# A change to a kernel

A Trainium2 kernel in Tile. Each change is traced through the code before it is run; then its result is given, and at the end why.

## The inputs

From the reference program:

~~~python
D_MODEL = 1024
BATCH = 1
SEQ = 2048
DEPTH = 1
N_META = 16
GRID_W = 64
Q_BLOCK = 128
ROPE_THETA = 10000.0
MLA_HEADS = 4
Q_LORA = 256
KV_LORA = 128
NOPE_DIM = 128
ROPE_DIM = 64
V_DIM = 128
QK_DIM = NOPE_DIM + ROPE_DIM
GQA_HEADS = 4
GQA_KV_HEADS = 2
GQA_DIM = 128
AXIAL_HALF = GQA_DIM // 2
MLA_WIDTH = MLA_HEADS * V_DIM
GQA_WIDTH = GQA_HEADS * GQA_DIM
MIX_WIDTH = MLA_WIDTH + GQA_WIDTH
IN_SPLITS = (Q_LORA, KV_LORA, ROPE_DIM, GQA_HEADS * GQA_DIM, GQA_KV_HEADS * GQA_DIM, GQA_KV_HEADS * GQA_DIM)
IN_COLS = sum(IN_SPLITS)
IN_OFFSETS = tuple(int(o) for o in np.cumsum(IN_SPLITS)[:-1])
N_EXPERTS = 32
TOP_K = 4
D_FF = D_MODEL
SWIGLU_LIMIT = 7.0
SWIGLU_ALPHA = 1.702
RMS_EPS = 1e-6
LN_EPS = 1e-5
DEEPNORM_ALPHA = (2.0 * DEPTH) ** 0.25
DEEPNORM_BETA = (8.0 * DEPTH) ** -0.25
kernel_name = 'hymba_mla_axialgqa_moe_deepnorm_encoder'
_drawn_inputs = setup_inputs
def setup_inputs(seed: int = 0) -> dict:
    key = jax.random.key(seed)
    ks = jax.random.split(key, 28)
    f32 = jnp.float32
    def nrm(k, shape, scale):
        return jax.random.normal(k, shape, f32) * scale
    def gain(k, shape):
        return 1.0 + 0.05 * jax.random.normal(k, shape, f32)
    Dp = DEPTH
    return {
        'x': jax.random.normal(ks[0], (BATCH, SEQ, D_MODEL), f32),
        'meta_tokens': nrm(ks[1], (N_META, D_MODEL), 1.0),
        'ln_emb_g': gain(ks[2], (D_MODEL,)),
        'ln_emb_b': nrm(ks[3], (D_MODEL,), 0.02),
        'w_in': nrm(ks[4], (Dp, D_MODEL, IN_COLS), D_MODEL ** -0.5),
        'g_q_a': gain(ks[5], (Dp, Q_LORA)),
        'w_q_b': nrm(ks[6], (Dp, Q_LORA, MLA_HEADS * QK_DIM), Q_LORA ** -0.5),
        'g_kv_a': gain(ks[7], (Dp, KV_LORA)),
        'w_kv_b': nrm(ks[8], (Dp, KV_LORA, MLA_HEADS * (NOPE_DIM + V_DIM)), KV_LORA ** -0.5),
        'g_q_gqa': gain(ks[9], (Dp, GQA_DIM)),
        'g_k_gqa': gain(ks[10], (Dp, GQA_DIM)),
        'g_o_mla': gain(ks[11], (Dp, MLA_WIDTH)),
        'g_o_gqa': gain(ks[12], (Dp, GQA_WIDTH)),
        'w_o': nrm(ks[13], (Dp, MIX_WIDTH, D_MODEL), DEEPNORM_BETA * MIX_WIDTH ** -0.5),
        'ln1_g': gain(ks[14], (Dp, D_MODEL)),
        'ln1_b': nrm(ks[15], (Dp, D_MODEL), 0.02),
        'w_router': nrm(ks[16], (Dp, D_MODEL, N_EXPERTS), D_MODEL ** -0.5),
        'b_router': nrm(ks[17], (Dp, N_EXPERTS), 0.01),
        'w_gate_up': nrm(ks[18], (Dp, N_EXPERTS, D_MODEL, 2 * D_FF), D_MODEL ** -0.5),
        'b_gate_up': nrm(ks[19], (Dp, N_EXPERTS, 2 * D_FF), 0.02),
        'w_down': nrm(ks[20], (Dp, N_EXPERTS, D_FF, D_MODEL), DEEPNORM_BETA * D_FF ** -0.5),
        'b_down': nrm(ks[21], (Dp, N_EXPERTS, D_MODEL), 0.02),
        'ln2_g': gain(ks[22], (Dp, D_MODEL)),
        'ln2_b': nrm(ks[23], (Dp, D_MODEL), 0.02),
    }
def setup_inputs(seed=0):
    import zlib
    import numpy as np
    out = dict(_drawn_inputs(seed))
    spreads = {}
    factors = {'b_router': 3.597, 'b_gate_up': 8.0, 'b_down': 6.418, 'ln2_b': 2.913}
    for name, (base, spread) in spreads.items():
        noise = np.random.default_rng([zlib.crc32(name.encode()), seed]).standard_normal(out[name].shape)
        drawn = base * np.exp(spread * noise) if base else spread * noise
        out[name] = __import__('jax').numpy.asarray(drawn.astype(out[name].dtype))
    for name, factor in factors.items():
        out[name] = (out[name] * factor).astype(out[name].dtype)
    return out
~~~

## The kernel

This version passes the check below. Parts that the changes do not touch are left out, as marked.

~~~python
import math
from contextlib import ExitStack
from functools import partial
from itertools import cycle
import numpy as np
import concourse.bass as bass
import concourse.tile as tile
from concourse import mybir
from concourse.bass import ds
from concourse.masks import make_identity
from concourse._compat import with_exitstack
F32 = mybir.dt.float32
F32R = mybir.dt.float32r
BF16 = mybir.dt.bfloat16
I32 = mybir.dt.int32
U32 = mybir.dt.uint32
AF = mybir.ActivationFunctionType
OP = mybir.AluOpType
AX = mybir.AxisListType
DRAM = bass.MemoryType.DRAM
PSUM = bass.MemoryType.PSUM
D = 1024
S = 2048
NM = 16
L = S + NM
NB = S // 128
H = 4
ROPE = 64
COLS = 1472
NE = 32
ALPHA = 2.0 ** 0.25
RMS_EPS = 1e-6
LN_EPS = 1e-5
# ... lines 34 to 37 left out
MLA_SCALE = 192.0 ** -0.5
GQA_SCALE = 128.0 ** -0.5
SAFE = 60.0
TS = S + 128
OB = 256
# ... lines 43 to 48 stand in the diff
    def cs(pos, dim):
        e = (-np.arange(0, dim, 2, dtype=np.float32) / np.float32(dim)).astype(np.float64)
        inv = np.power(10000.0, e).astype(np.float32)
        a = (pos.astype(np.float32)[:, None] * inv[None, :]).astype(np.float64)
        return np.cos(a).astype(np.float32), np.sin(a).astype(np.float32)
    pos = np.concatenate([np.arange(NM, L), np.arange(NM)])
    row = np.concatenate([np.repeat(np.arange(S // 64), 64), np.full(NM, -1)])
    col = np.concatenate([np.tile(np.arange(64), S // 64), np.arange(NM)])
    c1, s1 = cs(pos, 64)
    cr, sr = cs(row, 64)
    cc, sc = cs(col, 64)
    return np.ascontiguousarray(np.concatenate(
        [c1, c1, -s1, s1, cr, cr, cc, cc, -sr, sr, -sc, sc], axis=1))
class K:
    pass
def bcast(ap, n, parts=128):
    return bass.AP(tensor=ap.tensor, offset=ap.offset, ap=[[0, parts], [1, n]])
def col_view(ap, c):
    return bass.AP(tensor=ap.tensor, offset=ap.offset, ap=[[1, 128], [128, c]])
def setup(k, tc, ctx):
    nc = tc.nc
    k.tc, k.nc = tc, nc
    k.const = ctx.enter_context(tc.tile_pool(name="const", bufs=1))
    k.dram = ctx.enter_context(tc.tile_pool(name="dram", bufs=1, space=DRAM))
# ... lines 73 to 76 left out
    k.h_d = d("h_d", [S, D])
# ... lines 78 to 87 left out
    k.ones = k.const.tile([128, 128], F32, name="ones")
    nc.vector.memset(k.ones, 1.0)
    k.h1_d = d("h1_d", [S + 128, D])
    k.acc_d = d("acc_d", [S + 128, D])
    k.tbl_d = [d(f"tbl{i}", [NE * TS, 2]) for i in range(4)]
    k.ms = k.const.tile([128, NB // 4, 2, 4], F32, name="ms")
    k.flag = k.const.tile([1, 1], I32, name="flag")
    k.gshift = k.const.tile([128, 1], F32, name="gshift")
def split(k, hi, lo, src):
    k.nc.scalar.copy(hi, src)
    k.nc.vector.tensor_sub(lo, src, hi)
def rsqrt(k, *args):
    for _ in rsqrt_steps(k, *args):
        pass
def rsqrt_steps(k, pool, r, v, n, eps, name):
    nc = k.nc
    P, m = r.shape
    t = pool.tile([128, 2, 8], F32, name=name)
    w, y = t[:P, 0, :m], t[:P, 1, :m]
    nc.vector.tensor_scalar(w, v, 1.0 / n, eps, op0=OP.mult, op1=OP.add)
    nc.scalar.activation(y, w, AF.Sqrt)
    yield
    nc.vector.reciprocal(r, y)
    nc.vector.tensor_mul(w, w, r)
    nc.vector.tensor_mul(w, w, r)
    nc.vector.tensor_scalar(w, w, -0.5, 1.5, op0=OP.mult, op1=OP.add)
    nc.vector.tensor_mul(r, r, w)
def ln_stats(k, pool, src, P, name):
    nc = k.nc
    st = pool.tile([128, 2, 6], F32, name=name + "st")
    for i in range(2):
        nc.vector.bn_stats(st[:P, i], src[:P, i * 512:(i + 1) * 512])
    mv = pool.tile([128, 4], F32, name=name + "mv")
    nc.vector.bn_aggr(mv[:P, 0:2], st[:P].rearrange("p a b -> p (a b)"))
    rsqrt(k, pool, mv[:P, 2:3], mv[:P, 1:2], 1, LN_EPS, name + "rs")
    nc.vector.scalar_tensor_tensor(mv[:P, 3:4], mv[:P, 0:1], -1.0, mv[:P, 2:3], op0=OP.mult, op1=OP.mult)
    return mv
# ... lines 125 to 129 left out
def phase1(k, a):
    tc, nc = k.tc, k.nc
    with ExitStack() as ctx:
        wp = ctx.enter_context(tc.tile_pool(name="p1w", bufs=1))
        sb = ctx.enter_context(tc.tile_pool(name="p1s", bufs=2))
        ps = ctx.enter_context(tc.tile_pool(name="p1p", bufs=2, space=PSUM))
        lng = wp.tile([128, D], F32, name="lng")
        lnb = wp.tile([128, D], F32, name="lnb")
# ... lines 138 to 146 left out
        spare = cycle([("gh", [128, 3, 256], F32R, 2), ("gl", [128, 3, 256], F32R, 2), ("ev", [128, 2, 256], F32, 2),
                       ("sqt", [128, 2, 256], F32R, 2), ("rt", [128, 6, 128], F32, 1), ("rtt", [128, 6, 128], F32, 1)])
        wraw = {}
        def raw(n):
            name, shape, dtype, bufs = next(spare)
# ... lines 152 to 163 left out
        def load_b():
            qb = []
            for t in range(2):
                qb.append(sb.tile([128, 3, 256], F32R, name=("gh", "gl")[t]).rearrange("p a b -> p (a b)").bitcast(F32))
                nc.sync.dma_start(qb[t], a.w_q_b[0, t * 128:(t + 1) * 128, :])
            kv = []
            for t in range(2):
                kv.append(sb.tile([128, 2, 256], (F32, F32R)[t], name=("ev", "sqt")[t]).rearrange("p a b -> p (a b)").bitcast(F32))
# ... lines 172 to 197 left out
        def norm(B_):
            P, x = B_.P, B_.x
            mv = ln_stats(k, sb, x, P, "l0")
# ... lines 201 to 212 left out
                pt = ps.tile([128, 4, 128], F32, name="tr")
# ... lines 214 to 217 left out
        def z(B_, c):
# ... lines 219 to 221 left out
            pz = ps.tile([128, 512], F32, name="z", bufs=4)
# ... lines 223 to 228 left out
        def rot(B_, dst, src, mla, nh):
# ... lines 230 to 236 left out
            mv, m2v = [t[:P, :nh * w].rearrange("p (h w) -> p h w", w=w) for t in (m, m2)]
# ... lines 238 to 247 left out
        def low(B_):
            P, st = B_.P, sb.tile([128, 8], F32, name="st")
            B_.st = st
            pz = z(B_, 0)
# ... lines 252 to 268 left out
            pt = ps.tile([128, 4, 128], F32, name="tr")
# ... lines 270 to 278 left out
        def gqa_q(B_):
            P, st = B_.P, B_.st
# ... lines 281 to 283 left out
            pz = z(B_, 1)
# ... lines 285 to 290 left out
        def gqa_kv(B_):
            P, st, t0 = B_.P, B_.st, B_.t0
            pz = z(B_, 2)
# ... lines 294 to 305 left out
        def gqa_t(B_):
            P, t0 = B_.P, B_.t0
# ... lines 308 to 311 left out
                pt = ps.tile([128, 4, 128], F32, name="tr")
# ... lines 313 to 320 left out
        def val(B_, G):
            P, off, t0 = B_.P, B_.off, B_.t0
# ... lines 323 to 340 left out
        def qr_t(B_):
            P, t0 = B_.P, B_.t0
            pt = ps.tile([128, 4, 128], F32, name="tr")
# ... lines 344 to 349 left out
        def pair(G, t0, meta):
            n = G.n
            m = 1 if meta else 2
            def norms(h, sqt):
                pn = ps.tile([128, 512], F32, name="z", bufs=4)
                pv = pn.rearrange("p (a n) -> p a n", a=2)[:, :m, :n]
                nc.tensor.matmul(pv[:16], ones_r, sqt[:, :m, :n], start=True, stop=True)
                c = (t0 // 256) * H + h
                nc.vector.tensor_reduce(nn[:, :m, c:c + 1].rearrange("p a c -> p (a c)"), pv[:1], axis=AX.X, op=OP.max)
            last = None
            for h in range(H):
# ... lines 361 to 378 left out
                last = h, sqt
# ... lines 380 to 408 left out
        first = {0: z(blocks[0], 0)}
# ... lines 410 to 418 left out
        G = None
        rest = lambda: None
        for b in range(NB + 1):
            B_ = blocks[b]
            if b % 2 == 0:
                G = K()
# ... lines 425 to 431 left out
            rest = lambda: None
# ... lines 433 to 447 left out
            if b % 2 or B_.meta:
                rest = pair(G, (b - b % 2) * 128, B_.meta)
        gqa_t(B_)
        rest()
        rm = sb.tile([128, 2], F32, name="st")
        nc.vector.tensor_reduce(rm, rn, axis=AX.X, op=OP.max)
        pt = ps.tile([128, 4, 128], F32, name="tr")
# ... lines 455 to 464 left out
        gm = sb.tile([128, 8], F32, name="st")
# ... lines 466 to 470 left out
KC = [(i * 128, 128) for i in range(NB)] + [(S, MP)]
def row_max(k, sb, ps, buf):
    tc, nc = k.tc, k.nc
    flag = nc.values_load(k.flag[0:1, 0:1], min_val=0, max_val=1)
    with tc.If(flag != 0):
        for h in range(H):
            part = {}
            for i, (nm, src, n) in enumerate((("k", k.kn_d[h], L), ("q", k.qn_d[h], S), ("kr", k.kr_d, L),
                                              ("qr", k.qr_d[h], S))):
                rows = 64 if "r" in nm else 128
# ... lines 481 to 506 left out
def attention(k, a, pre):
    tc, nc = k.tc, k.nc
    with ExitStack() as ctx:
        ld = ctx.enter_context(tc.tile_pool(name="ald", bufs=2))
        sb = ctx.enter_context(tc.tile_pool(name="asb", bufs=2))
        kv = ctx.enter_context(tc.tile_pool(name="akv", bufs=1))
        rp = ctx.enter_context(tc.tile_pool(name="arp", bufs=1))
        ps = ctx.enter_context(tc.tile_pool(name="aps", bufs=2, space=PSUM))
# ... lines 515 to 588 left out
        def scores(u, i):
            st = ps.tile([128, 2, 512], F32, name="s")
            cs = KC[2 * i:2 * i + 2]
# ... lines 592 to 600 left out
            pf = sb.tile([128, 2, 512], F32, name="pf", bufs=3)
# ... lines 602 to 642 left out
        def finish(u):
# ... lines 644 to 666 left out
            row = (u.h if u.mla else H + u.h) * 128
            cs = slice(u.c * 512, u.c * 512 + 512)
# ... lines 669 to 689 left out
        for n, u in enumerate(units):
            key = (u.mla, u.h if u.mla else u.h // 2)
            if key not in heads:
# ... lines 693 to 698 left out
                else:
                    first = load_q(u) + ks[:2] + vs[:1]
# ... lines 701 to 715 left out
        late = {}
        go = rp.tile([128, 2 * H], F32, name="go")
        warm = ld.tile([1, 1], F32, name="warm")
        with tc.manual_schedule():
            first = [f() for f in first]
# ... lines 721 to 727 left out
        parts, done, end = {}, [], iter(())
# ... lines 729 to 750 left out
def big(pool, i, dtype=F32):
    t = pool.tile([128, BIG], F32R, name=f"big{i % 4}")
    return t if dtype == F32R else t.bitcast(dtype)
class Ahead:
    def __init__(self, k, a, pool):
        self.pool = pool
        self.k, self.a, self.raw, self.w = k, a, {}, []
        self.ssq = pool.tile([128, 512], F32, name="ssq")
# ... lines 759 to 784 left out
def project(k, a, pre):
# ... lines 786 to 794 left out
    k.r.spare = k.big.tile([128, 1], F32, name="spare")
    k.r.bias = k.const.tile([128, 16, NE], F32, name="biasT")
# ... lines 797 to 800 left out
    with ExitStack() as ctx:
        wp = ctx.enter_context(tc.tile_pool(name="ow", bufs=1))
        sb = ctx.enter_context(tc.tile_pool(name="os", bufs=2))
        ps = ctx.enter_context(tc.tile_pool(name="op", bufs=2, space=PSUM))
# ... lines 805 to 815 left out
        rs = wp.tile([128, NB // 4 * 8], F32, name="urs")
# ... lines 817 to 848 left out
        before = wp.tile([128, 128], BF16, name="before")
        nc.vector.tensor_scalar(before, diff, 0.0, None, op0=OP.is_gt)
# ... lines 851 to 854 left out
        ln = {}
        for n, src in (("g", a.ln1_g), ("b", a.ln1_b)):
            ln[n] = pre.pool.tile([128, D], F32, name="wor", bufs=2)
# ... lines 858 to 862 left out
        bdr = sb.tile([128, D], F32, name="at")
# ... lines 864 to 867 left out
            zero = sb.tile([128, D], F32, name="at")
# ... lines 869 to 876 left out
        class P:
            def rows(self, t):
# ... lines 879 to 890 left out
        def add(x, g):
            t, n, grp = g // 4, g // 2 % 2, g % 2
            ns = slice(n * 512, n * 512 + 512)
            if g == 0:
                x.r = sb.tile([128, 2, D], F32, name="r", bufs=3)
                x.st = sb.tile([128, 2, 2, 6], F32, name="l1st")
                x.mv = sb.tile([128, 2, 4], F32, name="l1mv")
# ... lines 898 to 905 left out
        def norm(x):
            root = rsqrt_steps(k, sb, x.mv[:, :x.nt, 2], x.mv[:, :x.nt, 1], 1, LN_EPS / ALPHA ** 2, "l1rs")
# ... lines 908 to 912 left out
            for t in range(x.nt):
                for ns in (slice(0, 512), slice(512, D)) if x.nt == 1 else (slice(0, D),):
                    nc.scalar.activation(x.r[:, t, ns], x.r[:, t, ns], AF.Identity, bias=x.mv[:, t, 3:4],
                                         scale=x.mv[:, t, 2:3])
# ... lines 917 to 926 left out
                pt = ps.tile([128, 4, 128], F32, name="tr")
# ... lines 928 to 993 left out
            pg = ps.tile([128, 4, 128], F32, name="tr")
# ... lines 995 to 998 left out
        def base(x, t, queue=nc.sync):
            at = sb.tile([128, D], F32, name="at")
# ... lines 1001 to 1006 left out
        def order(x):
# ... lines 1008 to 1027 left out
        groups = [(i, 2) for i in range(0, NB - 2, 2)] + [(NB - 2, 1), (NB - 1, 1)]
        xs = []
        u, raw = u0, pre.load_u(1)
        z = None
        for p, (t0, nt) in enumerate(groups):
# ... lines 1033 to 1040 left out
            last = norm(y) if y else iter(())
# ... lines 1042 to 1046 left out
            else:
                add(y, 4 * y.nt - 1)
            next(last, None)
            if t0 and t0 % 4 == 0:
                rms(t0 // 4)
# ... lines 1052 to 1054 left out
            next(last, None)
            if more:
                nu[2](1)
                u, h = nu, pre.load_h(sb, t0 // 2 + 1, "ht")
                if t0 + 4 < NB:
                    raw = pre.load_u(t0 // 2 + 2)
            next(last, None)
            if z:
                base(z, 0)
            if p == 0:
                add(x, 0)
                add(x, 2)
                mix(x, 3)
            mix(x, 1)
            if p:
                add(x, 0)
            add(x, 1)
            next(last, None)
# ... lines 1073 to 1085 left out
            if p:
                add(x, 2)
            if nt > 1:
                add(x, 3)
# ... lines 1090 to 1092 left out
            if nt > 1:
                mix(x, 5)
                add(x, 4)
# ... lines 1096 to 1099 left out
            if nt > 1:
                mix(x, 6)
                add(x, 5)
# ... lines 1103 to 1107 left out
            if nt > 1:
                mix(x, 7)
                add(x, 6)
            z = y
        rest = norm(y)
        mix(x, 0)
        add(y, 3)
        next(rest)
        mix(x, 1)
        for _ in rest:
            pass
        add(x, 0)
        add(x, 1)
        base(z, 0)
        base(z, 1)
        with tc.manual_schedule():
            rest = norm(x)
            mix(x, 2)
            turn(y, 0)
            add(x, 2)
            mix(x, 3)
            logits(y, 0)
            add(x, 3)
            next(rest)
            next(rest)
            choose(y)
            place(y)
            for _ in rest:
# ... lines 1136 to 1145 left out
            enter(x)
            k.r.bgu = big(k.big, 3)[:NE, :2 * D]
            nc.sync.dma_start(k.r.bgu, a.b_gate_up[0])
            base(y, 0)
            order(x)
# ... lines 1151 to 1163 stand in the diff
        def biases():
            pbias = ps.tile([128, 512], F32, name="g")
            bv = k.r.bgu.rearrange("e (m c t) -> e m t c", m=8, t=2)
            for m in range(8):
# ... lines 1168 to 1170 left out
            yield
            nc.scalar.copy(k.r.bias.rearrange("p m r -> p (m r)"), pbias)
        def leftover():
# ... lines 1174 to 1176 left out
            nc.vector.tensor_reduce(cc[:, 2:3], e, axis=AX.X, op=OP.add)
            nc.vector.tensor_sub(cc[:, 3:4], k.r.n, cc[:, 2:3])
            jr = wp.tile([NE, S // OB], F32, name="jr")
            nc.vector.tensor_scalar(jr, irow[:, :S // OB], float(OB), cc[:, 3:4], op0=OP.mult, op1=OP.is_lt)
            nc.vector.tensor_reduce(cc[:, 4:5], jr, axis=AX.X, op=OP.add)
            yield
            po = ps.tile([128, 512], F32, name="l")
            nc.tensor.matmul(po[:NE, 0:1], upper, cc[:, 4:5], start=True, stop=True)
            nc.tensor.matmul(po[:1, 64:65], k.ones[:NE, 0:1], cc[:, 4:5], start=True, stop=True)
# ... lines 1186 to 1188 left out
            nc.vector.scalar_tensor_tensor(cc[:, 7:8], ecol, float(TS), cc[:, 2:3], op0=OP.mult, op1=OP.add)
            nc.vector.scalar_tensor_tensor(cc[:, 0:1], cc[:, 5:6], -float(OB), cc[:, 7:8], op0=OP.mult, op1=OP.add)
# ... lines 1191 to 1195 left out
            yield
# ... lines 1197 to 1200 left out
            nc.vector.scalar_tensor_tensor(k.r.io, irow[:1], float(OB), po[:1, 256:256 + MAXI], op0=OP.mult, op1=OP.add)
        def biases_more():
            bv = k.r.bias.rearrange("c (m t) r -> c m t r", t=2)
            nc.vector.tensor_scalar_mul(biasa, bv[:, :, 0], SW_ALPHA)
            nc.vector.tensor_scalar_add(bv[:, :, 1], bv[:, :, 1], 1.0)
        def rows_of_biases():
            raws = []
            for c in range(2):
                raws.append(sb.tile([128, D], F32, name=f"y{c}", bufs=1))
                for i in range(2):
                    nc.sync.dma_start(raws[c][i * 32:i * 32 + 32], a.b_gate_up[0, :, c * D:c * D + D])
            nc.sync.dma_start(r2[0:32], k.r.R)
            nc.sync.dma_start(r2[32:64], k.r.R)
# ... lines 1214 to 1220 stand in the diff
            w, o = (a.w_gate_up, c * 256) if c < 8 else (a.w_down, (c - 8) * 256)
            src = w[0, ds(j.e, 1), :, o:o + 256]
            nc.sync.dma_start(raw, src.rearrange("o (t p) n -> p (o t) n", p=128))
            return raw
        def parts(j, c, raw):
            hi = sb.tile([128, 8, 256], F32R, name="whi", bufs=AHEAD_HI + 1)
            h = hi
            if c < 8 and j.mode != "ts":
                h = hi.rearrange("p t (two c) -> p t two c", two=2)
                raw = raw.rearrange("p t (c two) -> p t two c", two=2)
            nc.scalar.copy(h, raw)
            yield
            lo = sb.tile([128, 8, 256], F32R, name="wlo", bufs=AHEAD_LO + 1)
            l = lo
            if c < 8 and j.mode != "ts":
                l = lo.rearrange("p t (two c) -> p t two c", two=2)
            nc.vector.tensor_sub(l, raw, h)
            yield hi, lo
        def start(j):
            nb = (j.n + 127) // 128
            j.sl = k.big.tile([128, 4, 4, 2], F32, name="sl", bufs=3)
            for i in range(4):
                nc.sync.dma_start(j.sl[:, i, :nb], k.tbl_d[i][ds(j.off, nb * 128), :].rearrange("(j p) c -> p j c", p=128))
            j.tb = [(i * 128, min(128, j.n - i * 128)) for i in range(nb)]
        def index(j):
            j.idx = k.big.tile([128, 4], I32, name="idx", bufs=3)
            nb = len(j.tb)
            s2 = k.big.tile([128, 2, 4, 2], F32, name="sl2", bufs=2)
            nc.vector.tensor_add(s2[:, :, :nb], j.sl[:, 0:2, :nb], j.sl[:, 2:4, :nb])
# ... lines 1250 to 1256 stand in the diff
                nc.scalar.copy(j.sel, r2[:, j.r:j.r + 1].to_broadcast([64, 128]))
        def rows(j, i, xg=None):
            n = j.tb[i][1]
            if xg is None:
                xg = sb.tile([128, D], F32, name="xg")
            nc.gpsimd.indirect_dma_start(out=xg[:n], out_offset=None, in_=k.h1_d,
                                         in_offset=bass.IndirectOffsetOnAxis(ap=j.idx[:n, i:i + 1], axis=0))
            return xg
        def turns(j):
            n_ = j.n
            def one(i, g):
                if i == 0 and g == 0:
                    j.x = sb.tile([128, 8, 1024], F32R, name="x", bufs=1)
                if g == 0:
                    j.xg = j.early.pop(0) if j.early else rows(j, i)
                t0, n = j.tb[i]
                pt = ps.tile([128, 4, 128], F32, name="tr")
                for q in range(4):
                    c = g * 4 + q
                    nc.tensor.transpose(pt[:, q, :n], j.xg[:n, c * 128:(c + 1) * 128], k.ident[:n, :n])
                gs = slice(g * 4, g * 4 + 4)
                split(k, j.x[:, gs, t0:t0 + n], j.x[:, gs, n_ + t0:n_ + t0 + n], pt[:, :, :n])
            return [lambda i=i, g=g: one(i, g) for i in range(len(j.tb)) for g in range(2)]
        def gated(s, g, l, src):
            nc.vector.tensor_scalar(l, l, 1.0 + LIMIT, 1.0 - LIMIT, op0=OP.min, op1=OP.max)
            if isinstance(src, tuple):
                nc.vector.scalar_tensor_tensor(g, src[0], src[1], s, op0=OP.add, op1=OP.mult)
            else:
                nc.vector.tensor_mul(g, src, s)
            nc.vector.scalar_tensor_tensor(g, g, GATE_MAX, l, op0=OP.min, op1=OP.mult)
        def temps(n, w):
            return [sb.tile([128, 512], F32, name=x)[:n, :w] for x in ("ga", "li", "si")]
# ... lines 1289 to 1295 stand in the diff
            for i in range(8):
                nc.tensor.matmul(pz, j.x[:, i, :n], w[1][:, i], start=False, stop=i == 7)
            def after():
                g, l, s = temps(n, 128)
                nc.scalar.activation(s, pz[:, 0::2], AF.Sigmoid, scale=SW_ALPHA)
                nc.scalar.activation(l, pz[:, 1::2], AF.Identity, bias=k.ones[:n, 0:1])
                gated(s, g, l, pz[:, 0::2])
                yield
                pt = ps.tile([128, 4, 128], F32, name="tr")
                nc.tensor.transpose(pt[:, 0, :n], g, k.ident[:n, :n])
                yield
                nc.scalar.copy(j.ah[:, c, :n], pt[:, 0, :n])
                yield
                nc.vector.tensor_sub(j.al[:, c, :n], pt[:, 0, :n], j.ah[:, c, :n])
                yield
            return after()
        def up_ws(j, f, w):
            n = j.n
            o = []
            for t in range(2):
                pz = ps.tile([128, 512], F32, name="gl"[t])
                cs = slice(t * 128, t * 128 + 128)
                for i in range(8):
                    wh = w[0][:, i, cs]
                    if j.mode == "w3":
                        nc.tensor.matmul(pz[:, :n], wh, j.x[:, i, :n], start=i == 0, stop=False)
                        nc.tensor.matmul(pz[:, :n], wh, j.x[:, i, n:2 * n], start=False, stop=False)
                    else:
                        nc.tensor.matmul(pz[:, :2 * n], wh, j.x[:, i, :2 * n], start=i == 0, stop=False)
                for i in range(8):
                    nc.tensor.matmul(pz[:, :n], w[1][:, i, cs], j.x[:, i, :n], start=False, stop=i == 7)
                o.append(pz)
            bg, bl, ba = j.bias[:, 2 * f:2 * f + 1], j.bias[:, 2 * f + 1:2 * f + 2], j.biasa[:, f:f + 1]
            def after():
                g, l, s = temps(128, n)
                if j.mode == "w3":
                    nc.scalar.activation(s, o[0][:, :n], AF.Sigmoid, scale=SW_ALPHA, bias=ba)
                    nc.scalar.activation(l, o[1][:, :n], AF.Identity, bias=bl)
                    yield
                    gated(s, g, l, (o[0][:, :n], bg))
                else:
                    nc.scalar.activation(g, o[0][:, n:2 * n], AF.Identity, bias=bg)
                    nc.scalar.activation(l, o[1][:, n:2 * n], AF.Identity, bias=bl)
                    nc.vector.tensor_add(g, g, o[0][:, :n])
                    nc.scalar.activation(s, g, AF.Sigmoid, scale=SW_ALPHA)
                    yield
                    nc.vector.tensor_add(l, l, o[1][:, :n])
                    gated(s, g, l, g)
                yield
                nc.scalar.copy(j.ah[:, f, :n], g)
                yield
                nc.vector.tensor_sub(j.al[:, f, :n], g, j.ah[:, f, :n])
                yield
            return after()
        PASSES = [(p, 0, f) for f in range(7) for p in range(2)] + [(0, 1, f) for f in range(7)]
        PASSES += [(0, 0, 7), (1, 0, 7), (0, 1, 7)]
        def rows_out(j, i):
            n = j.tb[i][1]
# ... lines 1354 to 1359 stand in the diff
            def seg(o0, o1):
                for o in range(o0, o1):
# ... lines 1362 to 1370 stand in the diff
            n = j.n
            py = ps.tile([128, 512], F32, name="dn")[:, :n]
            def seg(o0, o1):
                for o in range(o0, o1):
                    p, q, f = PASSES[o]
                    nc.tensor.matmul(py, w[q][:, f, m * 128:m * 128 + 128], (j.ah, j.al)[p][:, f, :n],
                                     start=o == 0, stop=o == 23)
            def after():
                yt = sb.tile([128, 512], F32, name="ga")
                nc.scalar.copy(yt[:, :n], py)
                yield
                pt = ps.tile([128, 4, 128], F32, name="tr")
                for i, (t0, nt) in enumerate(j.tb):
                    nc.tensor.transpose(pt[:nt, i], yt[:, t0:t0 + nt], k.ident)
                yield
                cs = slice(c * 256 + m * 128, c * 256 + m * 128 + 128)
                for i, (t0, nt) in enumerate(j.tb):
                    nc.scalar.activation(j.y[i][:nt, cs], pt[:nt, i], AF.Copy, scale=j.gate[:nt, i, 1:2])
                    if c == 3 and m == 1:
# ... lines 1390 to 1396 stand in the diff
                r = order[len(jobs)]
# ... lines 1398 to 1404 stand in the diff
                start(j)
                jobs.append(j)
            return jobs[p]
        stream = [(p, c) for p in range(NE) for c in range(12)]
        raws, opened, got = [], [], []
        def fetch(n):
            while len(raws) < min(n, len(stream)):
                p, c = stream[len(raws)]
                raws.append(load(job(p), c))
        def high():
            i = len(opened)
            if i < len(stream) and i - len(got) <= AHEAD_HI - AHEAD_LO:
                fetch(i + 1)
                p, c = stream[i]
                opened.append(parts(job(p), c, raws[i]))
                next(opened[i])
        def low():
            i = len(got)
            if i < len(stream):
                if i == len(opened):
                    high()
                got.append(next(opened[i]))
# ... lines 1427 to 1430 left out
        class Line:
            after = late = None
            def step(self, seg, cuts, after, unit, fill, flush):
                if seg:
                    seg(0, cuts[0])
                finish(self.late)
                prev, self.after, self.late = self.after, after, None
                if flush:
                    finish(prev)
                next(prev or iter(()), None)
                if unit:
                    low()
                next(prev or iter(()), None)
                if unit:
                    high()
                next(prev or iter(()), None)
                self.late = prev
# ... lines 1448 to 1451 left out
        def run(line, j, get, after_j, units, extra={}):
            j.ah = sb.tile([128, 8, 512], F32R, name="ah", bufs=1)
            j.al = sb.tile([128, 8, 512], F32R, name="al", bufs=1)
            for f in range(8):
# ... lines 1456 to 1468 stand in the diff
                w = get(8 + c)
                for i in range(per):
                    seg, after = (down_ws if j.dw else down_ts)(j, c, i, w)
                    take = -(-len(nxt) // (4 * per - done))
# ... lines 1473 to 1478 stand in the diff
            fetch(1)
            index(j)
            for i in range(len(j.tb)):
                if i % 2 == 0:
                    t = big(k.big, 1 + i // 2)
                j.early.append(rows(j, i, t[:, i % 2 * D:i % 2 * D + D]))
            bias = biases()
            next(bias)
            rest = leftover()
            next(rest)
            first = turns(j)
            high()
            finish(bias)
            for t in first:
# ... lines 1493 to 1495 left out
            biases_more()
            low()
            for i in range(2, AHEAD_HI):
                high()
# ... lines 1500 to 1514 stand in the diff
            ov = j.bias.rearrange("c (m t) -> c m t", t=2)
            nc.sync.dma_start(ov, a.b_gate_up[0, ds(j.e, 1), :].rearrange("o (m c t) -> c (o m) t", m=8, t=2))
            j.biasa = sb.tile([128, 8], F32, name="obiasa")
            nc.vector.tensor_scalar_mul(j.biasa, ov[:, :, 0], SW_ALPHA)
# ... lines 1519 to 1523 left out
            line = Line()
            def piece(c):
                steps = parts(j, c, load(j, c))
                next(steps)
                return next(steps)
# ... lines 1529 to 1580 stand in the diff
    setup(k, tc, ctx)
    phase1(k, a)
    with tc.tile_pool(name="big", bufs=1) as k.big:
        with tc.tile_pool(name="pre", bufs=1) as pool:
# ... lines 1585 to 1592 stand in the diff
_OUT = ((1, S, D), 'float32')
def kernel(**inputs):
    import concourse.bacc as _bacc
    from concourse.bass_utils import run_bass_kernel_spmd as _run
    nc = _bacc.Bacc("TRN2", target_bir_lowering=False, num_devices=1)
# ... lines 1598 to 1609 left out
~~~

## The check

Each version is built for the chip and then run in the instruction-level simulator with its race detector on. The run must end, and the outputs must be finite and agree with the reference within bounds. A version can fail by a data race, a semaphore race, a deadlock, NaN or inf, wrong values, a read of memory that it has not written, or a refusal by the build. The simulator fills memory that was never written with NaN and refuses most reads of bytes that still belong to an earlier tile. Tile gives a tile its slot at its first write; tiles of one tag take their slots in the order in which the code first writes them, while other ready work may be reordered; a deadlock over slots is found when the kernel is built.

## Change 1, to the kernel above

~~~diff
--- before.py
+++ after.py
@@ -43,6 +43,7 @@
 CAPS = [512, 476, 444, 424, 376, 348, 332, 316, 316, 312, 312, 304, 300, 300, 292, 284,
         264, 244, 244, 232, 216, 212, 208, 200, 200, 188, 160, 128, 128, 128, 128, 128]
 MAXI = 8192 // OB + NE
+TICKS = [1, 2, 2, 2, 2, 2, 2, 0] + [0, 1, 1, 0, 1, 1, 0, 1, 1, 1] + [0] * 6
 def thin(n):
     return 256 < n <= 332 or 384 < n < 440
 def tables():
@@ -1151,13 +1152,13 @@
             gates(x)
             turn_g(x)
             base(x, 0, nc.scalar)
-def experts(k, a):
+def experts(k, a, out):
     tc, nc = k.tc, k.nc
     with ExitStack() as ctx:
         wp = ctx.enter_context(tc.tile_pool(name="ew", bufs=1))
         sb = ctx.enter_context(tc.tile_pool(name="es", bufs=2))
         ps = ctx.enter_context(tc.tile_pool(name="ep", bufs=2, space=PSUM))
-        bst = wp.tile([64, 2 * D], F32R, name="bst")
+        bst = wp.tile([128, 2 * D], F32R, name="bst")
         r2 = wp.tile([64, NE], F32, name="r2")
         biasa = wp.tile([128, 8, NE], F32, name="biasa")
         ecol, irow, crow, upper, spare = k.r.ecol, k.r.irow, k.r.crow, k.r.upper, k.r.spare
@@ -1214,7 +1215,7 @@
             yield
             for c in range(2):
                 cs = slice(c * D, c * D + D)
-                nc.scalar.copy(bst[:, cs], raws[c][:64])
+                nc.scalar.copy(bst[:64, cs], raws[c][:64])
                 nc.vector.tensor_sub(bst[32:64, cs], raws[c][32:64], bst[32:64, cs])
         def load(j, c):
             raw = big(k.big, c)[:, :2048].rearrange("p (t n) -> p t n", t=8)
@@ -1250,7 +1251,17 @@
             j.gate = k.big.tile([128, 4, 2], F32, name="gate", bufs=3)
             nc.vector.tensor_add(j.gate[:, :nb], s2[:, 0, :nb], s2[:, 1, :nb])
             free = k.big.tile([128, 4], F32, name="free", bufs=2)
-            nc.vector.tensor_scalar(free[:, :nb], j.gate[:, :nb, 0], 0.0, spare[:, 0:1], op0=OP.is_equal, op1=OP.mult)
+            row = spare[:, 0:1]
+            if j.last:
+                pf = ps.tile([128, 4, 128], F32, name="tr")
+                nc.tensor.matmul(pf[:, 0, 0:2], k.ones[0:1, :], j.gate[0:1, 0], start=True, stop=True)
+                f = k.big.tile([128, 2], F32, name="first")
+                nc.vector.tensor_scalar_max(f[:, 0:1], pf[:, 0, 0:1], 1.0)
+                nc.vector.tensor_copy(f[:, 1:2], pf[:, 0, 1:2])
+                row = f[:, 0:1]
+                nc.vector.tensor_scalar(free[:, :nb], j.gate[:, :nb, 0], 0.0, f[:, 1:2], op0=OP.is_equal, op1=OP.mult)
+                nc.vector.tensor_add(j.gate[:, :nb, 1], j.gate[:, :nb, 1], free[:, :nb])
+            nc.vector.tensor_scalar(free[:, :nb], j.gate[:, :nb, 0], 0.0, row, op0=OP.is_equal, op1=OP.mult)
             nc.vector.scalar_tensor_tensor(j.idx[:, :nb], j.gate[:, :nb, 0], -1.0, free[:, :nb], op0=OP.add, op1=OP.add)
             if j.mode == "ts":
                 j.sel = sb.tile([64, 128], F32R, name="sel")
@@ -1289,7 +1300,7 @@
         def up_ts(j, c, w):
             n = j.n
             pz = ps.tile([128, 512], F32, name="g")[:n, :256]
-            nc.tensor.matmul(pz, j.sel[:, :n], bst[:, c * 256:c * 256 + 256], start=True, stop=False)
+            nc.tensor.matmul(pz, j.sel[:, :n], bst[:64, c * 256:c * 256 + 256], start=True, stop=False)
             for i in range(8):
                 for o in (0, n):
                     nc.tensor.matmul(pz, j.x[:, i, o:o + n], w[0][:, i], start=False, stop=False)
@@ -1354,6 +1365,77 @@
             nc.gpsimd.indirect_dma_start(
                 out=k.acc_d, out_offset=bass.IndirectOffsetOnAxis(ap=j.idx[:n, i:i + 1], axis=0),
                 in_=j.y[i][:n], in_offset=None, compute_op=OP.add)
+        def ln_consts():
+            t = wp.tile([128, 2 * D], F32R, name="bst").bitcast(F32)
+            nc.sync.dma_start(t[:, :D], bcast(a.ln2_g, D))
+            nc.sync.dma_start(t[:, D:], bcast(a.ln2_b, D))
+            k.r.ln = t[:, :D], t[:, D:]
+        class Rows:
+            def __init__(self, x):
+                self.x = x
+                self.st = sb.tile([128, 4, 6], F32, name="l2st", bufs=4)
+                self.mv = sb.tile([128, 4], F32, name="l2mv", bufs=4)
+            def stats(self, i, n):
+                w = D // n
+                nc.vector.bn_stats(self.st[:, i], self.x[:, i * w:i * w + w])
+            def root(self, n):
+                nc.vector.bn_aggr(self.mv[:, 0:2], self.st[:, :n].rearrange("p a b -> p (a b)"))
+                self.rs = rsqrt_steps(k, sb, self.mv[:, 2:3], self.mv[:, 1:2], 1, LN_EPS, "l2rs")
+                next(self.rs)
+            def scale(self, to):
+                next(self.rs, None)
+                mv = self.mv
+                nc.vector.scalar_tensor_tensor(mv[:, 3:4], mv[:, 0:1], -1.0, mv[:, 2:3], op0=OP.mult, op1=OP.mult)
+                for h in HALVES:
+                    nc.scalar.activation(to[:, h], self.x[:, h], AF.Identity, bias=mv[:, 3:4], scale=mv[:, 2:3])
+            def shift(self, to):
+                g, b = k.r.ln
+                for h, e in zip(HALVES, (nc.vector, nc.gpsimd)):
+                    nc.vector.tensor_mul(to[:, h], to[:, h], g[:, h])
+                    e.tensor_add(to[:, h], to[:, h], b[:, h])
+        HALVES = slice(0, 512), slice(512, D)
+        def norms():
+            held = {}
+            for t in range(NB + 3):
+                if t < NB:
+                    name = ("xg", "y0", "xg", "y1", "y2", "y3")[t % 6]
+                    held[t] = Rows(sb.tile([128, D], F32, name=name, bufs=2 if name == "xg" else 1))
+                    nc.sync.dma_start(held[t].x, k.acc_d[t * 128:t * 128 + 128, :])
+                if 0 <= t - 1 < NB:
+                    x = held[t - 1]
+                    for i in range(2):
+                        x.stats(i, 2)
+                    x.root(2)
+                if 0 <= t - 2 < NB:
+                    x = held[t - 2]
+                    x.scale(x.x)
+                    x.shift(x.x)
+                if 0 <= t - 3 < NB:
+                    x = held.pop(t - 3)
+                    nc.sync.dma_start(out[0, (t - 3) * 128:(t - 2) * 128, :], x.x)
+                yield
+        def sums(j):
+            j.z = []
+            for i, (t0, n) in enumerate(j.tb):
+                if i % 2 == 0:
+                    t = big(k.big, i // 2)
+                x = Rows(t[:, i % 2 * D:i % 2 * D + D])
+                nc.gpsimd.indirect_dma_start(out=x.x, out_offset=None, in_=k.acc_d,
+                                             in_offset=bass.IndirectOffsetOnAxis(ap=j.idx[:, i:i + 1], axis=0))
+                j.z.append(x)
+        def rows_end(j, i, c, py):
+            x = j.z[i]
+            cs = slice(c * 256, c * 256 + 256)
+            nc.vector.scalar_tensor_tensor(x.x[:, cs], py, j.gate[:, i, 1:2], x.x[:, cs], op0=OP.mult, op1=OP.add)
+            x.stats(c, 4)
+            if c == 3:
+                x.root(4)
+                at = bass.IndirectOffsetOnAxis(ap=j.idx[:, i:i + 1], axis=0)
+                nc.gpsimd.indirect_dma_start(out=k.acc_d, out_offset=at, in_=x.x, in_offset=None)
+                y = sb.tile([128, D], F32, name=f"y{i}", bufs=1)
+                x.scale(y)
+                x.shift(y)
+                nc.gpsimd.indirect_dma_start(out=out[0], out_offset=at, in_=y, in_offset=None)
         def down_ts(j, c, i, w):
             t0, n = j.tb[i]
             py = ps.tile([128, 512], F32, name="dn")[:n, :256]
@@ -1362,9 +1444,12 @@
                     p, q, f = PASSES[o]
                     nc.tensor.matmul(py, (j.ah, j.al)[p][:, f, t0:t0 + n], w[q][:, f], start=o == 0, stop=o == 23)
             def after():
-                nc.scalar.activation(j.y[i][:n, c * 256:c * 256 + 256], py, AF.Copy, scale=j.gate[:n, i, 1:2])
-                if c == 3:
-                    rows_out(j, i)
+                if j.last:
+                    rows_end(j, i, c, py)
+                else:
+                    nc.scalar.activation(j.y[i][:n, c * 256:c * 256 + 256], py, AF.Copy, scale=j.gate[:n, i, 1:2])
+                    if c == 3:
+                        rows_out(j, i)
                 yield
             return seg, after()
         def down_ws(j, c, m, w):
@@ -1390,7 +1475,7 @@
                         rows_out(j, i)
                 yield
             return seg, after()
-        order = [i for p in zip(range(16), range(NE - 2, 14, -1)) for i in p][:NE - 1] + [NE - 1]
+        order = [i for p in zip(range(1, 16), range(NE - 1, 16, -1)) for i in p] + [16, 0]
         jobs = []
         def job(p):
             while len(jobs) <= p:
@@ -1398,7 +1483,7 @@
                 j = K()
                 j.r, j.n = r, CAPS[r]
                 j.mode = "ts" if j.n <= 128 else "w2" if j.n <= 248 else "w3"
-                j.dw = thin(j.n)
+                j.dw, j.last = thin(j.n), len(jobs) == NE - 1
                 j.e = nc.sync.value_load(k.r.eid[0:1, r:r + 1], min_val=0, max_val=NE - 1)
                 j.off = nc.sync.value_load(k.r.off[0:1, r:r + 1], min_val=0, max_val=(NE - 1) * TS)
                 j.bias, j.biasa, j.early = k.r.bias[:, :, r], biasa[:, :, r], []
@@ -1456,13 +1541,16 @@
                 w = get(f)
                 after = (up_ts if j.mode == "ts" else up_ws)(j, f, w)
                 line.step(None, [], after, units, [], False)
-                if f in extra:
-                    next(extra[f], None)
+                for g in extra.get(f, ()):
+                    next(g, None)
                 if f == 5 and after_j:
                     index(after_j)
             nb = len(j.tb)
             nxt = turns(after_j) if after_j else []
-            j.y = [sb.tile([128, D], F32, name=f"y{i}", bufs=1) for i in range(nb)]
+            if j.last:
+                sums(j)
+            else:
+                j.y = [sb.tile([128, D], F32, name=f"y{i}", bufs=1) for i in range(nb)]
             per = 2 if j.dw else nb
             done = 0
             for c in range(4):
@@ -1473,6 +1561,8 @@
                     first = done == 0
                     line.step(seg, [12, 21, 24] if first else [24], after, units and i == 0, nxt[:take], first)
                     nxt = nxt[take:]
+                    for g in extra.get(8 + done, ()):
+                        next(g, None)
                     done += 1
         with tc.manual_schedule():
             j = job(0)
@@ -1500,15 +1590,21 @@
             late = rows_of_biases()
             line = Line()
             for p in range(NE):
+                extra = {}
+                if p == 0:
+                    extra = {1: [late], 2: [rest], 3: [rest], 4: [late]}
+                elif p == NE - 1:
+                    ln_consts()
+                    ln = norms()
+                    extra = {f: [ln] * n for f, n in enumerate(TICKS)}
                 j = job(p)
-                run(line, j, lambda c: got[p * 12 + c], job(p + 1) if p + 1 < NE else None, True,
-                    {} if p else {1: late, 2: rest, 3: rest, 4: late})
+                run(line, j, lambda c: got[p * 12 + c], job(p + 1) if p + 1 < NE else None, True, extra)
             finish(line.late)
             finish(line.after)
         ni = nc.values_load(k.r.ni[0:1, 0:1], min_val=0, max_val=MAXI)
         with tc.For_i(0, ni) as it:
             j = K()
-            j.n, j.mode, j.dw, j.early = OB, "w3", False, []
+            j.n, j.mode, j.dw, j.last, j.early = OB, "w3", False, False, []
             j.e = nc.sync.value_load(k.r.ie[0:1, ds(it, 1)], min_val=0, max_val=NE - 1)
             j.off = nc.sync.value_load(k.r.io[0:1, ds(it, 1)], min_val=0, max_val=NE * TS - OB)
             j.bias = sb.tile([128, 16], F32, name="obias")
@@ -1529,52 +1625,18 @@
             run(line, j, piece, None, False)
             finish(line.late)
             finish(line.after)
-def last_norm(k, a, out):
-    tc, nc = k.tc, k.nc
-    with ExitStack() as ctx:
-        wp = ctx.enter_context(tc.tile_pool(name="fw", bufs=1))
-        sb = ctx.enter_context(tc.tile_pool(name="fs", bufs=2))
-        ctx.enter_context(tc.manual_schedule())
-        groups = [(0, 1), (1, 1)] + [(i, 2) for i in range(2, NB - 2, 2)] + [(NB - 2, 1), (NB - 1, 1)]
-        g = wp.tile([128, D], F32, name="ln2g")
-        b_ = wp.tile([128, D], F32, name="ln2b")
-        xs = []
-        for i, (b, n) in enumerate(groups):
-            x = wp.tile([128, n, D], F32, name=f"fx{i}")
-            rows = slice(b * 128, (b + n) * 128)
-            nc.sync.dma_start(x, k.acc_d[rows, :].rearrange("(t p) d -> p t d", p=128))
-            xs.append((x, n, rows))
-            if i == 0:
-                nc.scalar.dma_start(g, bcast(a.ln2_g, D))
-                nc.scalar.dma_start(b_, bcast(a.ln2_b, D))
-        def stats(x, n, rows):
-            st = sb.tile([128, 2, 2, 6], F32, name="l2st")
-            mv = sb.tile([128, 2, 4], F32, name="l2mv", bufs=3)
-            for t in range(n):
-                for i in range(2):
-                    nc.vector.bn_stats(st[:, t, i], x[:, t, i * 512:(i + 1) * 512])
-                nc.vector.bn_aggr(mv[:, t, 0:2], st[:, t].rearrange("p a b -> p (a b)"))
-            root = rsqrt_steps(k, sb, mv[:, :n, 2], mv[:, :n, 1], 1, LN_EPS, "l2rs")
-            next(root)
-            return mv, root
-        def scale(x, n, rows, mv, root):
-            next(root, None)
-            nc.vector.scalar_tensor_tensor(mv[:, :n, 3], mv[:, :n, 0], -1.0, mv[:, :n, 2], op0=OP.mult, op1=OP.mult)
-            for t in range(n):
-                nc.scalar.activation(x[:, t], x[:, t], AF.Identity, bias=mv[:, t, 3:4], scale=mv[:, t, 2:3])
-        def shift(x, n, rows):
-            for t in range(n):
-                nc.vector.tensor_mul(x[:, t], x[:, t], g)
-                nc.gpsimd.tensor_add(x[:, t], x[:, t], b_)
-            nc.sync.dma_start(out[0, rows, :].rearrange("(t p) d -> p t d", p=128), x)
-        held = {}
-        for i in range(len(xs) + 2):
-            if 1 <= i <= len(xs):
-                scale(*xs[i - 1], *held.pop(i - 1))
-            if i < len(xs):
-                held[i] = stats(*xs[i])
-            if i >= 2:
-                shift(*xs[i - 2])
+            row = k.big.tile([128, 4], I32, name="idx", bufs=3)
+            nc.vector.tensor_scalar(row[:, :len(j.tb)], j.gate[:, :len(j.tb), 0], -1.0, 0.0, op0=OP.add, op1=OP.max)
+            for i in range(len(j.tb)):
+                at = bass.IndirectOffsetOnAxis(ap=row[:, i:i + 1], axis=0)
+                x = Rows(sb.tile([128, D], F32, name="xg"))
+                nc.gpsimd.indirect_dma_start(out=x.x, out_offset=None, in_=k.acc_d, in_offset=at)
+                for h in range(2):
+                    x.stats(h, 2)
+                x.root(2)
+                x.scale(x.x)
+                x.shift(x.x)
+                nc.gpsimd.indirect_dma_start(out=out[0], out_offset=at, in_=x.x, in_offset=None)
 @with_exitstack
 def kernel_body(ctx: ExitStack, tc: tile.TileContext, a, out):
     k = K()
@@ -1585,8 +1647,7 @@
             pre = Ahead(k, a, pool)
             attention(k, a, pre)
             project(k, a, pre)
-        experts(k, a)
-    last_norm(k, a, out)
+        experts(k, a, out)
 _INS = ['x', 'meta_tokens', 'ln_emb_g', 'ln_emb_b', 'w_in', 'g_q_a', 'w_q_b', 'g_kv_a', 'w_kv_b', 'g_q_gqa',
         'g_k_gqa', 'g_o_mla', 'g_o_gqa', 'w_o', 'ln1_g', 'ln1_b', 'w_router', 'b_router', 'w_gate_up', 'b_gate_up',
         'w_down', 'b_down', 'ln2_g', 'ln2_b']
~~~

### Trace

1. The hunks in order.
- `TICKS` is added: 24 counts.
- `bst` grows to 128 partitions and its users are sliced `[:64]`.
- `index` gains a last-job branch: a PSUM tile of tag "tr", a tile "first", and new `row` and gate values.
- `ln_consts`, `Rows`, `norms`, `sums` and `rows_end` are added. They touch tags "bst", "l2st" and "l2mv" (bufs 4), "l2rs" (bufs 2), "xg", "y0".."y3", "big0" and "big1", and DRAM `acc_d` and `out`.
- `down_ts` branches on `j.last`, and `order` now ends in 16, 0.
- `run` calls lists of generators, also after each down step.
- The leftover loop normalises its own rows, and `last_norm` goes.

2. `order`: `zip(range(1, 16), range(NE - 1, 16, -1))` gives 1,31,2,30,...,15,17, which is 30 entries. With 16 and 0 appended there are 32 distinct ranks. `len(jobs) == NE - 1` is evaluated before the append, so the last job is rank 0: `n` = 512, mode "w3", `thin(512)` false, four blocks of 128, `down_ts`. The first job is now rank 1, n = 476, whose last block has 92 rows, and `rows` slices `[:n]`. Nothing breaks there.

3. `bst` has its tag taken twice in a bufs=1 pool. Readers of the first tile are "ts" jobs, ranks 27 to 31, at positions 1, 3, 5, 7 and 9. The second tile is first written at p = 31, so the first is releasable by then. The loop's jobs are "w3" and never read it. Closed.

4. `index` for the last job: `k.ones[0:1, :]` is [1,128] and `j.gate[0:1, 0]` is [1,2], both F32 in SBUF, with the output in PSUM. K = 1 is legal. The two Vector reads each take one PSUM input. The result is row+1 and weight of slot 0 on all partitions. Empty slots get that row and weight, so `idx` repeats the first token's row. The Trainium skill's DMA page says that a repeated index in a plain scatter leaves one writer's data. Every duplicate gathers the same `h1_d` and `acc_d` row and carries the same weight, so whichever lands holds the same values. Closed, because the scatter in `rows_end` has no `compute_op`.

5. Does `norms` read `acc_d` before job 30's last add? Job 30 is rank 16, n = 264, with `dw` true. At f = 0 of job 31 `line.step` runs three `next(prev...)` calls on its last `after`: copy, transposes, then the activations and `rows_out`. The first tick comes after that step, so the adds precede the read in the code and the dependency on `acc_d` orders them.

6. Are "big0" and "big1" taken by `sums` in conflict with the last weights? Unit c = 8 loads big0 and c = 9 big1. `get(8)` needs `got[8]` before the first down step, and it indexes a Python list, so `low()` for unit 8 has run by f = 7 at the latest. The low part of unit 9 comes at f = 7. The gather of z[2] then waits on GpSimd's queue, while Vector's instructions up to that `low()` depend on none of the gathers. The constants `AHEAD_HI` and `AHEAD_LO` are left out. No cycle shows here.

7. The tick timetable: `TICKS[:8]` sums to 13, so t = 0..12 run during the ups (t = 11, 12 at f = 6, none at f = 7). The entries from index 8 are 0,1,1,0,1,1,0,1,1,1. So `done` 1 runs t = 13, `done` 2 t = 14, `done` 4 t = 15, `done` 5 t = 16, `done` 7 t = 17, `done` 8 t = 18, and `done` 9 exhausts it. The dense writes of `out` end at `done` 8. The first scatter to `out` is of `done` 12. That order holds.

8. Tags "y0".."y3" and "xg": block t = 13 takes y0, 14 xg, 15 y1, each freed three ticks later. `rows_end` takes y0 first at `done` 12's tail, after t = 18. Blocks 1 and 7 on y0 are six ticks apart. Closed.

9. Tag "l2st", bufs=4, has two users at once: do four slots suffice? `sums` makes four `Rows` between f = 7 and down step 0, but `st` takes its slot at the first `bn_stats`. The `after` of down step d is run inside step d+1, by `next(prev or iter(()), None)`, and `rows_end` runs whole in that one `next`. The tick follows the step. First writes of "l2st" in code order:
- step 1: z[0] (c = 0); tick t = 13: R12, whose `root(2)` follows at once, so it frees.
- step 2: z[1]; tick t = 14: R13, freed the same way.
- step 3: z[2]; no tick.
- step 4: z[3]; tick t = 15: R14.

10. How long does z[i] hold its slot? `x.stats(c, 4)` writes `st[:, c]` for c = 0..3, and `x.root(4)` reads all four under `if c == 3`. For z[0] that is the tail of `done` 12, run in step 13. So from step 4 on z[0], z[1], z[2] and z[3] hold all four slots, and the first release comes in step 13.

11. R14's first write, `nc.vector.bn_stats(self.st[:, i], ...)` at t = 15, needs a fifth slot. On Vector it stands, in code order, before z[0]'s c = 1 instructions of step 5 and therefore before its `bn_aggr` in step 13. The loop lies under `with tc.manual_schedule():`, which should keep that order. R14 waits for z[0]'s release, and z[0]'s release stands behind R14: a cycle. It would be avoided only if Vector work from steps 5 to 13 were moved ahead of R14.

12. Could another tag ease it? `mv` of z is first written in `root`, at c = 3, so "l2mv" has no such pile-up. "l2rs" pairs a root with the previous block's scale, two at most. Only "l2st" is short, by one slot.

13. The leftover loop: `j.last` is False, `row` clamps empty slots to row 0, and `Rows` uses "xg" and free "l2st" slots. Row 0 is then rewritten from its own sum. Nothing there comes earlier than step 11.

14. Weighing: the other places traced, step 6 apart, close on printed lines. The shortage of "l2st" follows from counts: four held across c = 0..3, and R14 and R15 still to come. A slot cycle is found at build. The forecast is a deadlock, with the remaining doubt on whether the scheduler may move Vector work past the blocked `bn_stats`.

Verdict before the run: it deadlocks (chance of passing: 17 in 100).

### Result

The version deadlocked.

~~~text
DeadlockException: Deadlock detected!
Tile l2st_43095 (needed by I-43177, InstBNStats from kernel.py::1380) is waiting for a slot of tag 'l2st' (without tag= or offset=, a tile's tag is its name) of pool 'es' (bufs=4); all of that tag's slots are held by l2st_42956, l2st_42961, l2st_42967, l2st_42972.
Tile dn_43242 (needed by I-43243, InstMatmult from kernel.py::1445) is waiting for a slot of tag 'dn' (without tag= or offset=, a tile's tag is its name) of pool 'ep' (bufs=2); all of that tag's slots are held by dn_43144, dn_43196.
If the tiles on a line above must be live at the same time, raise bufs= for their tag or give some of them another tag.
  line 1667, in kernel: with tile.TileContext(nc) as tc:
~~~

## Trying a fix

Steps 9 to 11 found it. `l2st_43095` is the block statistics tile refused in `bn_stats`; `l2st_42956` to `l2st_42972` are the four of `sums`, filling `bufs=4`. The `dn` line follows from the stalled evacuations. A fifth slot must be supplied; it can serve successive ticks.

~~~diff
--- before.py
+++ after.py
@@ -1374,5 +1374,5 @@
             def __init__(self, x):
                 self.x = x
-                self.st = sb.tile([128, 4, 6], F32, name="l2st", bufs=4)
+                self.st = sb.tile([128, 4, 6], F32, name="l2st", bufs=5)
                 self.mv = sb.tile([128, 4], F32, name="l2mv", bufs=4)
             def stats(self, i, n):
~~~

Four slots may stay with `sums` until their c = 3 tails, while each block in `norms` takes the fifth and returns it at its own `bn_aggr` in the same tick. At most two `l2mv` and two `l2rs` tiles live together. The patch adds 96 bytes per partition to pool `es`, whose total is partly left out. Repeated indices in the scatters and the `big1` gather remain the larger risks behind the deadlock. Chance of passing: 77 in 100.

The patched version passed the check.

The run confirms that one more `l2st` slot removes the slot cycle, and it bears out the space guess for pool `es`, whose total rests partly on left-out lines; the patched version was not run on a chip. The patch cures the fault and keeps the whole change. While the four sums are held, each block of `norms` must reuse the one slot left. A tag of their own with four slots for the tiles of `sums` should remove the cycle as well.

## Why change 1 failed

The message gives part of the rule that decides: without `tag=` or `offset=` a tile's tag is its name, and the tiles of one tag share `bufs` slots. A tile holds its slot from its first write to its last use. A wait for a slot becomes a deadlock when every release that could end it is ordered behind the waiting write.

Before the change these lines were protected by their one kind of user: `last_norm` kept its statistics in a pool of its own and finished each group's statistics in one call of `stats`, so no `l2st` tile stayed open across other work.

On a chip. The build stops while the instructions are being ordered, so no program exists and nothing reaches a chip.

The trace in hindsight. The forecast was right. Steps 9 to 11 decided it, and the counts in steps 7, 9 and 10 hold when they are recounted.

Step 11 rested on a guess that `manual_schedule` "should keep that order"; the message settles that doubt. Step 6 rested on `AHEAD_HI` and `AHEAD_LO`, which are left out; the patched version keeps that use of `big0` and `big1` and passes. No second fault was named, and the run showed none.

To carry over. When a tag gets a second user whose work is interleaved with the first, count how many of its tiles are live at once, from first write to last use, across both users, and compare with `bufs`. Where the count is larger, check whether a release that the waiting write needs is itself ordered behind that write; if not, the write only waits.
